# A change to a kernel

A Trainium2 kernel in Tile for eight cores. Each change is traced through the code before it is run; then its result is given, and at the end why.

## The inputs

From the reference program:

~~~python
D_MODEL = 1024
BATCH = 1
SEQ = 512
DEPTH = 1
CHUNK = 64
HEAD_DIM = 64
SWA_Q_HEADS = 8
SWA_KV_HEADS = 2
SWA_WINDOW = 128
SWA_WIN_CHUNKS = SWA_WINDOW // CHUNK
FOX_HEADS = 8
FOX_BLOCK = 128
MEM_LEN = 256
MEM_HEADS = 4
MEM_HEAD_DIM = D_MODEL // MEM_HEADS
D_FF = 2816
N_BRANCH = 2
ROPE_THETA = 10000.0
LN_EPS = 1e-5
NEG_INF = -1e30
ALPHA = (2.0 * DEPTH) ** 0.25
BETA = (8.0 * DEPTH) ** -0.25
SWA_Q = SWA_Q_HEADS * HEAD_DIM
SWA_KV = SWA_KV_HEADS * HEAD_DIM
FOX_W = FOX_HEADS * HEAD_DIM
IN_SIZES = (SWA_Q, SWA_KV, SWA_KV, FOX_W, FOX_W, FOX_W, FOX_HEADS, N_BRANCH * D_MODEL)
kernel_name = "hybrid_swa_sink_fox_macaron_deepnorm_layer"
~~~

The reference program's inputs, by name, type and shape, before any split over the cores:

~~~text
x: bfloat16 [1, 512, 1024]
mem: bfloat16 [1, 256, 1024]
ffn1_w_gate: bfloat16 [1, 1024, 2816]
ffn1_w_up: bfloat16 [1, 1024, 2816]
ffn1_w_down: bfloat16 [1, 2816, 1024]
ln1_g: bfloat16 [1, 1024]
ln1_b: bfloat16 [1, 1024]
mix_w_in: bfloat16 [1, 1024, 4360]
mix_b_gate: bfloat16 [1, 2, 1024]
mix_b_forget: bfloat16 [1, 8]
swa_sinks: bfloat16 [1, 8]
mix_w_branch_swa: bfloat16 [1, 512, 1024]
mix_w_branch_fox: bfloat16 [1, 512, 1024]
mix_w_out: bfloat16 [1, 1024, 1024]
ln2_g: bfloat16 [1, 1024]
ln2_b: bfloat16 [1, 1024]
mem_w_q: bfloat16 [1, 1024, 1024]
mem_w_k: bfloat16 [1, 1024, 1024]
mem_w_v: bfloat16 [1, 1024, 1024]
mem_w_o: bfloat16 [1, 1024, 1024]
ln3_g: bfloat16 [1, 1024]
ln3_b: bfloat16 [1, 1024]
ffn2_w_gate: bfloat16 [1, 1024, 2816]
ffn2_w_up: bfloat16 [1, 1024, 2816]
ffn2_w_down: bfloat16 [1, 2816, 1024]
ln4_g: bfloat16 [1, 1024]
ln4_b: bfloat16 [1, 1024]
~~~

## The kernel

This version passes the check below. Parts that the changes do not touch are left out, as marked.

~~~python
import numpy as np
import ml_dtypes
import concourse.bass as bass
import concourse.tile as tile
from concourse import mybir
BF = mybir.dt.bfloat16
F32 = mybir.dt.float32
ACT = mybir.ActivationFunctionType
ALU = mybir.AluOpType
AX = mybir.AxisListType
GROUP = [list(range(8))]
CORES = ("core_a", "core_b", "hbm")
ALPHA = 2.0 ** 0.25
EPS = 1e-5
NEG = -1e30
SYNC = mybir.DependencyInfo(mybir.DependencyClass.Sync, mybir.DependencyReason.DATA)
LN_SET, EXP_SET, SILU_SET = "natural_log_exp_and_others", "exp_and_others", "silu_and_others"
def input_shard_spec():
    return {
        "ffn1_w_gate": (None, None, CORES),
        "ffn1_w_up": (None, None, CORES),
        "ffn1_w_down": (None, CORES, None),
        "ffn2_w_gate": (None, None, CORES),
        "ffn2_w_up": (None, None, CORES),
        "ffn2_w_down": (None, CORES, None),
        "mem_w_k": (None, None, CORES),
        "mem_w_v": (None, None, CORES),
    }
def _constants():
    bf = ml_dtypes.bfloat16
    pos = np.arange(512, dtype=np.float64)
    inv = 10000.0 ** (-np.arange(32, dtype=np.float64) / 32)
    ang = pos[None, :] * np.tile(inv, 2)[:, None]
    rope = np.tile(np.stack([np.cos(ang), np.sin(ang)], axis=1), (2, 1, 1)).astype(bf)
    ident = np.eye(128)
    rot = np.zeros((128, 128))
    for m in range(128):
        if m % 64 < 32:
            rot[m + 32, m] = -1.0
        else:
            rot[m - 32, m] = 1.0
    causal = np.where(np.arange(128)[None, :] <= np.arange(128)[:, None], 0.0, NEG)
    q, k = np.arange(128)[:, None] // 64, np.arange(192)[None, :] // 64 - 1
    band = np.where((k <= q) & (k >= q - 1), 0.0, NEG)
    first = np.where(band[:, 64:] == 0.0, 0.0, NEG)
    res = []
    for a in (ALPHA, 2 * ALPHA):
        h = np.float64(bf(a))
        res += [ident * h, ident * np.float64(bf(a - h))]
    mats = np.concatenate([ident, rot, causal, band, first] + res, axis=1).astype(bf)
    pick = np.zeros((8, 40, 128))
    for c in range(8):
        pick[c, c::32, :] = -8.0
    return rope, mats, pick.astype(bf)
def kernel(tc, ins, outs):
    nc = tc.nc
    out = outs[0]
    pid = nc.partition_id()
    rope_np, mats_np, pick_np = _constants()
    rope_d = nc.inline_tensor(rope_np, name="rope_table")
    mats_d = nc.inline_tensor(mats_np, name="mats_table")
    pick_d = nc.inline_tensor(pick_np, name="pick_table")
    V, S, T, G = nc.vector, nc.scalar, nc.tensor, nc.gpsimd
    def after(dma, inst):
        tc.add_manual_dep(dma.ins, inst.ins.name, SYNC, reason="keep the DMA queues short")
    E = mybir.EngineType
    with tc.sbuf_pool(name="sb", bufs=1) as sb, tc.psum_pool(name="ps", bufs=1) as ps, \
            tc.manual_schedule(engines={E.PE, E.Activation, E.DVE, E.SP}):
        def bank(name="pb", dt=F32, cols=512):
            return ps.tile([128, cols], dt, tag="pb", bufs=8, name=name)
        xx = sb.tile([128, 2, 4, 1024], BF, tag="xx", name="xx")
        xtok = xx[:, 0]
        mats = sb.tile([128, mats_np.shape[1]], BF, name="mats")
        def load_x(t):
            nc.sync.dma_start(out=xtok[:, t, :], in_=ins["x"][0, t * 128:(t + 1) * 128, :])
        S.dma_start(out=mats[:, 0:128], in_=mats_d[:, 0:128])
        load_x(0)
        load_x(1)
        ident, rotm, causal = mats[:, 0:128], mats[:, 128:256], mats[:, 256:384]
        band, first = mats[:, 384:576], mats[:, 576:704]
        alpha1 = [mats[:, 704 + 128 * i:832 + 128 * i] for i in range(2)]
        alpha2 = [mats[:, 960 + 128 * i:1088 + 128 * i] for i in range(2)]
        def load_ffn(n, between=lambda: None):
            wg = sb.tile([128, 8, 352], BF, tag="wg", name=f"wg{n}")
            wu = sb.tile([128, 8, 352], BF, tag="wu", name=f"wu{n}")
            wd = sb.tile([128, 3, 1024], BF, tag="wd", name=f"wd{n}")
            for hf in range(2):
                for w, k in ((wg, "gate"), (wu, "up")):
                    nc.sync.dma_start(out=w[:, 4 * hf:4 * hf + 4, :], in_=ins[f"ffn{n}_w_{k}"][0].rearrange("(k p) f -> p k f", p=128)[:, 4 * hf:4 * hf + 4, :])
                if hf == 0:
                    between()
            d = ins[f"ffn{n}_w_down"]
            nc.sync.dma_start(out=wd[:, 0:2, :], in_=d[0, 0:256, :].rearrange("(k p) f -> p k f", p=128))
            nc.sync.dma_start(out=wd[0:96, 2, :], in_=d[0, 256:352, :])
            return wg, wu, wd
        def load_x_rest():
            load_x(2)
            load_x(3)
        wg1, wu1, wd1 = load_ffn(1, load_x_rest)
        vrow = sb.tile([80, 128], BF, name="vrow")
        NV = ["ln1_g", "ln1_b", "ln2_g", "ln2_b", "ln3_g", "ln3_b", "ln4_g", "ln4_b"]
        for i, n in enumerate(NV):
            G.dma_start(out=vrow[8 * i:8 * i + 8, :], in_=ins[n][0].rearrange("(k p) -> k p", p=128))
        bfor = sb.tile([8, 1], BF, name="bfor")
        G.dma_start(out=bfor[:], in_=ins["mix_b_forget"].rearrange("o h -> h o"))
        for i in range(2):
            G.dma_start(out=vrow[64 + i:65 + i, :], in_=ins["mix_b_gate"][0, i].rearrange("(k p) -> k p", p=128)[bass.ds(pid, 1), :])
        sinkb = sb.tile([128, 1], BF, name="sinkb")
        G.dma_start(out=sinkb[:], in_=ins["swa_sinks"][0:1, bass.ds(pid, 1)].partition_broadcast(128))
        pick = sb.tile([40, 128], BF, name="pick")
        G.dma_start(out=pick[:], in_=pick_d[bass.ds(pid, 1), :, :].rearrange("o h m -> h (o m)"))
        w_in = ins["mix_w_in"][0].rearrange("(k p) f -> p k f", p=128)
        wmix = sb.tile([128, 8, 3, 2, 64], BF, name="wmix")
        kvh = (pid >> 2) * 64
        for j, cols in enumerate(((768 + 64 * pid, 1280 + 64 * pid), (64 * pid, 512 + kvh), (1792 + 64 * pid, 640 + kvh))):
            for b in range(2):
                nc.sync.dma_start(out=wmix[:, :, j, b, :], in_=w_in[:, :, bass.ds(cols[b], 64)])
        wfor = sb.tile([128, 8, 8], BF, name="wfor")
        nc.sync.dma_start(out=wfor[:], in_=w_in[:, :, 2304:2312])
        nc.sync.dma_start(out=mats[:, 128:], in_=mats_d[:, 128:])
        rope = sb.tile([128, 2, 512], BF, name="rope")
        memtok = sb.tile([128, 2, 1024], BF, tag="memtok", name="memtok")
        nc.sync.dma_start(out=memtok[:], in_=ins["mem"][0].rearrange("(m p) d -> p m d", p=128))
        memw = sb.tile([128, 2, 8, 128], BF, tag="memw", name="memw")
        for i, k in enumerate(("mem_w_k", "mem_w_v")):
            nc.sync.dma_start(out=memw[:, i], in_=ins[k][0].rearrange("(p k) f -> p k f", k=8))
        wgt = sb.tile([128, 8, 2, 128], BF, name="wgt")
        memT = sb.tile([128, 8, 256], BF, tag="memT", name="memT")
        wbr = sb.tile([128, 8, 1024], BF, name="wbr")
        wbr_fox = ins["mix_w_branch_fox"][0].rearrange("(h p) f -> p h f", p=64)
        nc.sync.dma_start(out=wbr[0:64, 0:4], in_=wbr_fox[:, 0:4])
        nc.sync.dma_start(out=rope[:], in_=rope_d[:, :, :])
        wbr_swa = ins["mix_w_branch_swa"][0].rearrange("(h p) f -> p h f", p=64)
        warm = sb.tile([128, 512], BF, name="warm")
        V.memset(warm[:], 0.0)
        ones = sb.tile([128, 128], BF, name="ones")
        V.memset(ones[:], 1.0 / 1024)
        one8 = sb.tile([8, 1], F32, name="one8")
        V.memset(one8[:], 1.0)
        eps1 = sb.tile([128, 1], F32, name="eps1")
        V.memset(eps1[:], EPS)
        eps4 = sb.tile([128, 1], F32, name="eps4")
        V.memset(eps4[:], 4 * EPS)
        psb = sb.tile([128, 4, 256], BF, name="psb")
        G.memset(psb[:], 0.0)
        fsend = sb.tile([40, 68], BF, name="fsend")
        G.memset(fsend[:], 0.0)
        pp = sb.tile([40, 8], BF, name="pp")
        G.memset(pp[:], 0.0)
        vf1 = sb.tile([128, 4, 65], BF, name="vf1")
        vs1 = sb.tile([128, 4, 65], BF, name="vs1")
        vsp = sb.tile([128, 4, 65], BF, name="vsp")
# ... lines 153 to 155 left out
        def spin(n):
            p = bank("pw")
            for i in range(n):
                T.matmul(p[:], warm[:, 0:128], warm[:], start=True, stop=True)
        S.preload_act_table_set(SILU_SET)
        spin(5)
        xT = xx[:, 1].rearrange("p a b -> p (a b)").rearrange("p (k t) -> p k t", k=8)
        def transpose_x(t, pk):
            for k in range(8):
                T.transpose(pk[k // 4][:, k % 4 * 128:k % 4 * 128 + 128], xtok[:, t, k * 128:(k + 1) * 128], ident)
            S.copy(xT[:, 0:4, t * 128:(t + 1) * 128], pk[0][:, 0:512].rearrange("p (k t) -> p k t", k=4))
            V.tensor_copy(xT[:, 4:8, t * 128:(t + 1) * 128], pk[1][:, 0:512].rearrange("p (k t) -> p k t", k=4))
        for t in range(2):
            transpose_x(t, [bank("xtp", BF), bank("xtp", BF)])
        xlate = [bank("xtp", BF, 1024) for _ in range(2)]
        xown = sb.tile([128, 8, 64], BF, name="xown")
        def late_x(t):
            transpose_x(t, [xlate[i][:, 512 * (t - 2):512 * (t - 1)] for i in range(2)])
        def ffn_hidden(xin, wg, wu, n, early):
            h = sb.tile([128, 3, 512], BF, tag="h", name=f"h{n}")
            w2 = (wg, wu)
            pa, pb = bank("pga"), bank("pgb")
            acc = [[bank("pgu") for i in range(2)] for f in range(2)]
            def part(f, i, kk, t0=0, t1=512):
                for k in kk:
                    T.matmul(acc[f][i][:, t0:t1], w2[i][:, k, f * 128:f * 128 + 128], xin(k, t0, t1), start=k == 0 and t0 == 0, stop=k == 7, skip_group_check=True)
            def part64(kk, t0=0, t1=512):
                for k in kk:
                    for i in range(2):
                        T.matmul(pa[64 * i:64 * i + 64, t0:t1], w2[i][:, k, 256:320], xin(k, t0, t1), start=k == 0 and t0 == 0, stop=k == 7, skip_group_check=True)
            def part32(kk):
                for k in kk:
                    for j in range(2):
                        for i in range(2):
                            r = 64 * j + 32 * i
                            T.matmul(pb[r:r + 32, 0:256], w2[i][:, k, 320:352], xin(k, 256 * j, 256 * j + 256), start=k == 0, stop=k == 7, tile_position=(0, r))
            def silu():
                return sb.tile([128, 512], F32, tag="silu", bufs=2, name="silu")
            def glu(f):
                s = silu()
                S.activation(s[:], acc[f][0][:], ACT.Silu)
                V.scalar_tensor_tensor(out=h[:, f, :], in0=s[:], scalar=0.5, in1=acc[f][1][:], op0=ALU.mult, op1=ALU.mult)
            early(part, part64, part32)
            kk = range(4, 8)
            part64(kk)
            part32(kk)
            s = silu()
            S.activation(s[64:128, :], pa[0:64, :], ACT.Silu)
            V.scalar_tensor_tensor(out=h[0:64, 2, :], in0=s[64:128, :], scalar=0.5, in1=pa[64:128, :], op0=ALU.mult, op1=ALU.mult)
            s = silu()
            for j in range(2):
                g, u = slice(64 * j, 64 * j + 32), slice(64 * j + 32, 64 * j + 64)
                S.activation(s[u, 0:256], pb[g, 0:256], ACT.Silu)
                V.scalar_tensor_tensor(out=h[64:96, 2, 256 * j:256 * j + 256], in0=s[u, 0:256], scalar=0.5, in1=pb[u, 0:256], op0=ALU.mult, op1=ALU.mult)
            for f in range(2):
                for i in range(2):
                    part(f, i, kk)
                glu(f)
            S.preload_act_table_set(LN_SET)
            return h
        FT = [128, 128, 96]
        FORDER = [0, 2, 1]
        PIECES = [(0, 4), (4, 6), (6, 7), (7, 8)]
        def ffn_down(h, wd, n):
            send = [sb.tile([128, 8, (b - a) * 64], BF, tag=f"ys{i}", name=f"ys{i}") for i, (a, b) in enumerate(PIECES)]
            recv = [sb.tile([128, 8, (b - a) * 64], BF, tag=f"yr{i}", name=f"yr{i}") for i, (a, b) in enumerate(PIECES)]
            for i, (a, b) in enumerate(PIECES):
                banks = {}
                stagger = FORDER[:2] if i == 0 else []
                for dt in range(a, b) if i == 0 else ():
                    banks[dt] = bank("pd")
                    for f in stagger:
                        w = FT[f]
                        T.matmul(banks[dt][:], wd[0:w, f, dt * 128:(dt + 1) * 128], h[0:w, f, :], start=f == 0, stop=False)
                for dt in range(a, b):
                    dst = send[i][:, :, (dt - a) * 64:(dt - a + 1) * 64]
                    view = lambda p: p.rearrange("p (s t) -> p s t", t=64)
                    if dt < 7:
                        p = banks[dt] if i == 0 else bank("pd")
                        for f in FORDER[len(stagger):]:
                            w = FT[f]
                            T.matmul(p[:], wd[0:w, f, dt * 128:(dt + 1) * 128], h[0:w, f, :], start=f == 0, stop=f == 1)
                        if dt % 2:
                            S.copy(dst, view(p[:]))
                        else:
                            V.tensor_copy(dst, view(p[:]))
                    else:
                        for c in range(2):
                            p = bank("pd")
                            for f in FORDER:
                                w = FT[f]
                                T.matmul(p[:, 0:256], wd[0:w, f, dt * 128:(dt + 1) * 128], h[0:w, f, 256 * c:256 * c + 256], start=f == 0, stop=f == 1)
                            if c:
                                fin = V.tensor_copy(dst[:, 4:8], view(p[:, 0:256]))
                            else:
                                S.copy(dst[:, 0:4], view(p[:, 0:256]))
            with tc.collective(replica_groups=GROUP, shared_outs=[y[:] for y in recv], sems=len(PIECES)) as cc:
                for i in range(len(PIECES)):
                    inc = cc.remote_dma_broadcast_einops(recv[i][:], send[i][:], remote_sem=cc.sems[i], rearrange="R p S f -> S p R f")
                    cc.wait_inc(cc.sems[i], inc, acquire=[recv[i][:]])
            return recv, fin
        THIRDS = [(0, 2), (2, 4), (4, 8)]
        def layer_norm(parts, zpart, vi, eps, name, pieces, on_piece=lambda a, b, x: None, fill=lambda: spin(8), act_fill=lambda: None, vec_fill=lambda: None):
            z = sb.tile([128, 8, 64], F32, tag="z", name="z")
            zb = sb.tile([128, 8, 2, 64], BF, tag="zb", name="zb")
            pst, pmean = bank("pst"), bank("pmean")
            src = []
            for i, (a, b) in enumerate(parts):
# ... lines 264 to 266 left out
                if b == 8:
                    V.tensor_tensor(out=zb[:, a:b, 1, :], in0=zb[:, a:b, 0, :], in1=zb[:, a:b, 0, :], op=ALU.mult)
                else:
                    S.activation(zb[:, a:b, 1, :], zb[:, a:b, 0, :], ACT.Square)
            for a, b in parts:
                for k in range(a, b):
                    T.matmul(pmean[:, 0:64], ones[:], zb[:, k, 0, :], start=k == 0, stop=k == 7)
                    T.matmul(pst[:, 0:128], ones[:], zb[:, k].rearrange("p a t -> p (a t)"), start=k == 0, stop=k == 7)
            fill()
            msq = sb.tile([128, 64], F32, tag="msq", name="msq")
            S.activation(msq[:], pmean[:, 0:64], ACT.Square)
            act_fill()
            mean = sb.tile([128, 64], F32, tag="mean", name="mean")
            V.tensor_copy(mean[:], pst[:, 0:64])
            xo = sb.tile([128, 8, 64], BF, name=name)
            u = sb.tile([128, 8, 64], BF, tag="lnu", name="lnu")
            var = sb.tile([128, 64], F32, tag="var", name="var")
            V.tensor_tensor(out=var[:], in0=pst[:, 64:128], in1=msq[:], op=ALU.subtract)
            V.tensor_scalar(out=var[:], in0=var[:], scalar1=0.0, scalar2=None, op0=ALU.max)
            rstd = sb.tile([128, 64], F32, tag="rstd", name="rstd")
            S.activation(rstd[:], var[:], ACT.Ln, bias=eps[:])
            S.activation(rstd[:], rstd[:], ACT.Exp, scale=-0.5)
            def rep(t, n):
                return t[:].unsqueeze(1).to_broadcast([128, n, 64])
            def center(a, b):
                for c, d, p in src:
                    e, f = max(a, c), min(b, d)
                    if e < f:
                        V.tensor_tensor(out=z[:, e:f], in0=p[:, e - c:f - c], in1=rep(mean, f - e), op=ALU.subtract)
                        yield
            def gain(a, b):
                V.tensor_tensor(out=z[:, a:b], in0=z[:, a:b], in1=vrep[:, vi, a:b], op=ALU.mult)
            def scale(a, b):
                V.tensor_tensor(out=u[:, a:b], in0=z[:, a:b], in1=rep(rstd, b - a), op=ALU.mult)
            def shift(a, b):
                fin = V.tensor_tensor(out=xo[:, a:b], in0=u[:, a:b], in1=vrep[:, vi + 1, a:b], op=ALU.add)
                on_piece(a, b, xo)
                return fin
            def chain(a, b):
                yield from center(a, b)
                for f in (gain, scale, shift):
                    last = f(a, b)
                    yield last
            first, *others = [chain(*p) for p in pieces]
            for n, fin in enumerate(first):
                if n == 1:
                    vec_fill()
            lead, tail = others if len(others) == 2 else (iter(()), others[0])
            for fin in lead:
                next(tail, None)
            for fin in tail:
                pass
            return xo, fin
        def ffn_residual(xres, recv):
            banks = {}
            for a, b in PIECES:
                banks[a] = bank("pr")
                for i in range(2):
                    T.matmul(banks[a][:, 0:(b - a) * 64], alpha1[i], xres[:, a:b].rearrange("p a t -> p (a t)"), start=i == 0, stop=False)
            def zpart(a, b):
                p = banks[a][:, 0:(b - a) * 64]
                y = recv[PIECES.index((a, b))]
                for r in range(8):
                    T.matmul(p, ident, y[:, r, :], start=False, stop=r == 7)
                return p
            return zpart
        def gather(cc, xg, xo):
            for (a, b), sem, g in zip(THIRDS, cc.sems, xg):
                inc = cc.remote_dma_broadcast_einops(g.rearrange("p r a t -> p r (a t)"), xo[:, a:b].rearrange("p a t -> p (a t)"),
                                                     remote_sem=sem, repeat="R p f -> S p R f")
                cc.wait_inc(sem, inc, acquire=[g])
        def gathered(name):
            g = sb.tile([128, 8 * 8 * 64], BF, tag="xg", name=name)
            views = [g[:, 512 * a:512 * b].rearrange("p (r a t) -> p r a t", r=8, a=b - a) for a, b in THIRDS]
            def rows(k, t0=0, t1=512):
                i = [a <= k < b for a, b in THIRDS].index(True)
                return views[i][:, t0 // 64:t1 // 64, k - THIRDS[i][0], :]
            def core(k, r):
                i = [a <= k < b for a, b in THIRDS].index(True)
                return views[i][:, r, k - THIRDS[i][0], :]
            return g, views, rows, core
        def vectors():
            vp = bank("vp", BF)
            T.transpose(vp[:, 0:66], vrow[0:66, :], ident[0:66, 0:66])
            vec = sb.tile([128, 66], F32, name="vec")
            V.tensor_copy(vec[:], vp[:, 0:66])
            bgh = sb.tile([128, 2], F32, name="bgh")
            V.tensor_scalar(out=bgh[:], in0=vec[:, 64:66], scalar1=0.5, scalar2=None, op0=ALU.mult)
            vrep = sb.tile([128, 8, 8, 64], BF, name="vrep")
            for i in range(8):
                G.tensor_copy(vrep[:, i], vec[:, 8 * i:8 * i + 8].unsqueeze(2).to_broadcast([128, 8, 64]))
            sink = sb.tile([128, 1], F32, name="sink")
            V.tensor_copy(sink[:], sinkb[:])
            nsink = sb.tile([128, 1], F32, name="nsink")
            V.tensor_scalar(out=nsink[:], in0=sinkb[:], scalar1=-1.0, scalar2=None, op0=ALU.mult)
            bfor32 = sb.tile([8, 1], F32, name="bfor32")
            V.tensor_copy(bfor32[:], bfor[:])
            return vec, bgh, vrep, sink, nsink, bfor32
        def early1(part, part64, part32):
            kk = range(4)
            def both(t0, t1):
                for i in range(2):
                    for f in range(2):
                        part(f, i, kk, t0, t1)
            both(0, 256)
            late_x(2)
            part64(kk, 0, 256)
            late_x(3)
            V.tensor_copy(xown[:], xT[:, :, bass.ds(pid * 64, 64)])
            both(256, 384)
            both(384, 512)
            part64(kk, 256, 512)
            part32(kk)
        h1 = ffn_hidden(lambda k, t0, t1: xT[:, k, t0:t1], wg1, wu1, 1, early1)
        vec, bgh, vrep, sink, nsink, bfor32 = vectors()
        yrecv, y_last = ffn_down(h1, wd1, 1)
        for i in range(2):
            d = nc.sync.dma_start(out=wgt[:, :, i, :], in_=w_in[:, :, bass.ds(2312 + 1024 * i + 128 * pid, 128)])
            if not i:
                after(d, y_last)
        nc.sync.dma_start(out=wbr[0:64, 4:8], in_=wbr_fox[:, 4:8])
        nc.sync.dma_start(out=wbr[64:128, 0:2], in_=wbr_swa[:, 0:2])
        kvs = sb.tile([128, 512], BF, name="kvs")
        memb = {}
        def memory_transposes():
            for k in range(0, 8, 2):
                p = memb[k] = bank("mtp", BF)
                for kk in range(2):
                    for m in range(2):
                        T.transpose(p[:, (2 * kk + m) * 128:(2 * kk + m + 1) * 128], memtok[:, m, bass.ds(k + kk, 128, 8)], ident)
        def memory_copy(e, k):
            e(memT[:, k:k + 2, :].rearrange("p a m -> p (a m)"), memb[k][:])
        resid1 = ffn_residual(xown, yrecv)
        x1, x1_last = layer_norm(PIECES, resid1, 0, eps1, "x1", THIRDS, fill=memory_transposes,
                                 act_fill=lambda: memory_copy(S.copy, 0), vec_fill=lambda: memory_copy(V.tensor_copy, 2))
        memory_copy(S.copy, 4)
        memory_copy(S.copy, 6)
        pkv, pv2 = bank("pkv"), bank("pv2")
        for k in range(8):
            T.matmul(pkv[:, 0:256], memw[:, 0, k, :], memT[:, k, :], start=k == 0, stop=k == 7)
            for m in range(2):
                T.matmul(pv2[:, m * 128:(m + 1) * 128], memT[:, k, m * 128:(m + 1) * 128], memw[:, 1, k, :], start=k == 0 and m == 0, stop=k == 7, skip_group_check=True)
        S.copy(kvs[:, 0:256], pkv[:, 0:256])
        kvs_last = V.tensor_copy(kvs[:, 256:512], pv2[:, 0:256])
        x1g, x1v, x1r, x1c = gathered("x1g")
        fg = sb.tile([40, 8, 68], BF, name="fg")
        kvm = sb.tile([128, 8, 512], BF, name="kvm")
        with tc.collective(replica_groups=GROUP, shared_outs=[x1g[:], fg[:], kvm[:]], sems=5) as cc:
            gather(cc, x1v, x1)
            lo, hi = slice(0, 64), slice(64, 128)
            pB, pQ, pK = bank("pB"), bank("pQ"), bank("pK")
            def project(p, j, kk):
                for k in kk:
                    T.matmul(p[:], wmix[:, k, j].rearrange("p a d -> p (a d)"), x1r(k), start=k == 0, stop=k == 7)
            def project_fox(kk):
                for k in kk:
                    T.matmul(pQ[lo, :], wmix[:, k, 0, 0, :], x1r(k), start=k == 0, stop=k == 7)
                    T.matmul(pK[hi, :], wmix[:, k, 0, 1, :], x1r(k), start=k == 0, stop=k == 7)
            def values(kk):
                for k in kk:
                    for r in range(8):
                        T.matmul(pV[64 * (r % 2):64 * (r % 2) + 64, r // 2 * 128:r // 2 * 128 + 128], x1c(k, r), wmix[:, k, 2].rearrange("p a d -> p (a d)"),
                                 start=k == 0 and r < 2, stop=k == 7, skip_group_check=True)
            project_fox(range(2))
            project(pB, 1, range(2))
            pf = bank("pf")
            for k in range(8):
                T.matmul(pf[0:8, 0:64], wfor[:, k, :], x1[:, k, :], start=k == 0, stop=k == 7)
            fz = sb.tile([8, 64], F32, name="fz")
            fa = sb.tile([8, 64], F32, name="fa")
            S.activation(fa[:], pf[0:8, 0:64], ACT.Abs, bias=bfor32[:])
            S.activation(fa[:], fa[:], ACT.Exp, scale=-1.0)
            S.activation(fa[:], fa[:], ACT.Ln, bias=1.0)
            V.tensor_scalar(out=fz[:], in0=pf[0:8, 0:64], scalar1=bfor32[:], scalar2=None, op0=ALU.add)
            fl = sb.tile([8, 64], F32, name="fl")
            V.scalar_tensor_tensor(out=fl[:], in0=fz[:], scalar=0.0, in1=fa[:], op0=ALU.min, op1=ALU.subtract)
            V.tensor_tensor_scan(out=fz[:], data0=one8[:].to_broadcast([8, 64]), data1=fl[:], initial=0.0, op0=ALU.mult, op1=ALU.add)
            V.tensor_copy(fsend[0:8, 0:64], fz[:])
            V.tensor_tensor(out=fsend[32:40, 0:64], in0=fz[:], in1=fsend[0:8, 0:64], op=ALU.subtract)
            fsend_last = V.tensor_tensor(out=fsend[0:8, 64:65], in0=fz[:, 63:64], in1=fsend[0:8, 63:64], op=ALU.subtract)
            S.preload_act_table_set(EXP_SET)
            pc, prot, pV = bank("pc"), bank("prot"), bank("pV")
            project_fox(range(2, 4))
            project(pB, 1, range(2, 4))
            values(range(2))
            inc = cc.remote_dma_broadcast_einops(fg[:], fsend[:], remote_sem=cc.sems[3], repeat="R p f -> S p R f")
            cc.wait_inc(cc.sems[3], inc, acquire=[fg[:]])
            inc = cc.remote_dma_broadcast_einops(kvm[:], kvs[:], remote_sem=cc.sems[4], repeat="R p f -> S p R f")
            cc.wait_inc(cc.sems[4], inc, acquire=[kvm[:]])
        project_fox(range(4, 8))
        project(pB, 1, range(4, 8))
        qf = sb.tile([64, 512], BF, name="qf")
        kf = sb.tile([64, 512], BF, name="kf")
        S.copy(qf[:], pQ[lo, :])
        S.copy(kf[:], pK[hi, :])
        tot = sb.tile([8, 8], F32, name="tot")
        V.tensor_tensor(out=tot[:], in0=fg[0:8, :, 63], in1=fg[0:8, :, 64], op=ALU.add)
        pre = sb.tile([8, 9], F32, name="pre")
        V.tensor_tensor_scan(out=pre[:, 1:9], data0=one8[:].to_broadcast([8, 8]), data1=tot[:], initial=0.0, op0=ALU.mult, op1=ALU.add)
        V.tensor_copy(pp[0:8, 1:8], pre[:, 1:8])
        V.tensor_tensor(out=pp[32:40, 1:8], in0=pre[:, 1:8], in1=pp[0:8, 1:8], op=ALU.subtract)
        braw = sb.tile([128, 512], BF, name="braw")
# ... lines 469 to 472 left out
        ra = sb.tile([128, 512], F32, tag="silu", bufs=2, name="ra")
        V.tensor_tensor(out=ra[:], in0=pB[:], in1=rope[:, 0, :], op=ALU.mult)
        crep = sb.tile([128, 512], F32, tag="crep", name="crep")
        crep_last = S.copy(crep[:], pc[:])
        wout = sb.tile([128, 8, 1024], BF, tag="xx", name="wout")
        src = ins["mix_w_out"][0].rearrange("(k p) f -> p k f", p=128)
        after(nc.sync.dma_start(out=wbr[64:128, 2:8], in_=wbr_swa[:, 2:8]), fsend_last)
        after(nc.sync.dma_start(out=wout[:, 0:4], in_=src[:, 0:4]), crep_last)
        wqo = sb.tile([128, 2, 8, 1024], BF, name="wqo")
        wq_src, wo_src = [ins[n][0].rearrange("(k p) f -> p k f", p=128) for n in ("mem_w_q", "mem_w_o")]
        def softmax(i, pscore, cols, n, mask, nm, init, dst):
            tt = sb.tile([128, 512], F32, tag="tt", bufs=4, name="tt")
            V.tensor_tensor_reduce(out=tt[:, 0:n], in0=pscore[:, cols:cols + n], in1=mask, scale=-0.125, scalar=init, op0=ALU.add, op1=ALU.min, accum_out=nm[:, i:i + 1])
            S.activation(dst, tt[:, 0:n], ACT.Exp, scale=-1.0, bias=nm[:, i:i + 1])
        nmf = sb.tile([128, 4], F32, name="nmf")
        pj = [sb.tile([128, 128 * (i + 1)], BF, name=f"pj{i}") for i in range(4)]
        def fox_scores(i):
            p = bank("psf")
            qi = slice(128 * i, 128 * i + 128)
            if i:
                T.matmul(p[:, 0:128 * i], qf[:, qi], kf[:, 0:128 * i], start=True, stop=True)
            T.matmul(p[:, qi], qf[:, qi], kf[:, qi], start=True, stop=False)
            T.matmul(p[:, qi], ident, causal, start=False, stop=True)
            return p
        def fox_exp(i, p):
            n = 128 * (i + 1)
            softmax(i, p, 0, n, crep[:, 0:n], nmf, 3e38, pj[i][:])
        def fox_transpose(p, i, c):
            for t in range(i + 1):
                T.transpose(p[:, c + 128 * t:c + 128 * t + 128], pj[i][:, 128 * t:128 * t + 128], ident)
        def fox_values(i, p, ptj):
            for t in range(i + 1):
                T.matmul(p[:, i % 2, 0, :], ptj[:, 128 * t:128 * t + 128], vf1[:, t, :], start=t == 0, stop=t == i)
        def swa_transpose(h, p):
            for i in (2 * h, 2 * h + 1):
                for b in range(2):
                    T.transpose(p[:, 256 * (i % 2) + 128 * b:256 * (i % 2) + 128 * b + 128], psb[:, i, 128 * b:128 * b + 128], ident)
        def swa_values(i, p, ptj):
            c = 256 * (i % 2)
            for b, v in enumerate((vsp[:, max(i - 1, 0), :], vs1[:, i, :])):
                T.matmul(p[:, i % 2, 1, :], ptj[:, c + 128 * b:c + 128 * b + 128], v, start=b == 0, stop=b == 1)
        ot = sb.tile([128, 512], BF, name="ot")
        osb = sb.tile([128, 4, 2, 64], BF, name="osb")
        inv = sb.tile([128, 2, 2, 2], F32, name="inv")
        def normalise(p, h):
            V.reciprocal(inv[:, h], p[:, :, :, 64])
            V.tensor_tensor(out=osb[:, 2 * h:2 * h + 2].rearrange("p i j d -> p (i j) d"), in0=p[:, :, :, 0:64].rearrange("p i j d -> p (i j) d"),
                            in1=inv[:, h].rearrange("p i j -> p (i j)").unsqueeze(2).to_broadcast([128, 4, 64]), op=ALU.mult)
        def features(h):
            p = bank("pot", BF)
            for i in range(2):
                T.transpose(p[:, 128 * i:128 * i + 128], osb[:, 2 * h + i].rearrange("p j d -> p (j d)"), ident)
            return V.tensor_copy(ot[:, 256 * h:256 * h + 256], p[:, 0:256])
        gsend = sb.tile([128, 2, 8, 64], BF, tag="memtok", name="gsend")
        def gate_matmuls(p, b, kk):
            for k in kk:
                T.matmul(p[:], wgt[:, k, b, :], x1r(k), start=k == 0, stop=k == 7)
        rb = sb.tile([128, 512], F32, tag="silu", bufs=2, name="rb")
        qr = sb.tile([64, 512], BF, name="qr")
        kr = sb.tile([64, 512], BF, name="kr")
# ... lines 533 to 539 left out
        V.tensor_tensor(out=rb[:], in0=prot[:], in1=rope[:, 1, :], op=ALU.mult)
        G.tensor_tensor(out=qr[:], in0=ra[lo, :], in1=rb[lo, :], op=ALU.add)
# ... lines 542 to 544 left out
        after(nc.sync.dma_start(out=wout[:, 4:8], in_=src[:, 4:8]), kr_last)
        values(range(2, 8))
        pv4 = pV[:].rearrange("p (t d) -> p t d", t=4)
        nms = sb.tile([128, 4], F32, name="nms")
# ... lines 549 to 558 left out
        t32 = sb.tile([128, 896], BF, name="t32")
        t10 = sb.tile([128, 384], BF, name="t10")
        u0 = sb.tile([128, 512], BF, name="u0")
        u1 = sb.tile([128, 512], BF, name="u1")
# ... lines 563 to 601 left out
        gr = sb.tile([128, 2, 8, 64], BF, tag="memT", name="gr")
        oh = sb.tile([128, 8, 64], BF, name="oh")
        with tc.collective(replica_groups=GROUP, shared_outs=[gr[:], oh[:]], sems=3) as cc:
            for i, (dst, src) in enumerate(((gr[:, 0], gsend[:, 0]), (oh[:], ot[:].rearrange("p (s t) -> p s t", s=8)), (gr[:, 1], gsend[:, 1]))):
                inc = cc.remote_dma_broadcast_einops(dst, src, remote_sem=cc.sems[i], rearrange="R p S f -> S p R f")
                cc.wait_inc(cc.sems[i], inc, acquire=[dst])
        m1 = sb.tile([128, 8, 64], F32, tag="silu", bufs=2, name="m1")
        m2 = sb.tile([128, 8, 64], F32, tag="silu", bufs=2, name="m2")
        mT = sb.tile([128, 8, 64], BF, name="mT")
# ... lines 611 to 618 left out
        def gated(c, b, m):
            sl = slice(4 * c, 4 * c + 4)
            V.scalar_tensor_tensor(out=m[:, sl], in0=gr[:, b, sl, :], scalar=1.0, in1=pbr[c][b][:, 0:256].rearrange("p (a t) -> p a t", a=4), op0=ALU.add, op1=ALU.mult)
        gated(0, 0, m1)
        gated(1, 0, m1)
        for c in range(2):
            gated(c, 1, m2)
            sl = slice(4 * c, 4 * c + 4)
            V.tensor_tensor(out=mT[:, sl], in0=m1[:, sl], in1=m2[:, sl], op=ALU.add)
        for i, w in enumerate((wq_src, wo_src)):
            for a, b in ((0, 2), (2, 4), (4, 8)):
                d = nc.sync.dma_start(out=wqo[:, i, a:b], in_=w[:, a:b])
                if not i and a < 4:
                    after(d, gate_last if a else ot_last)
        wg2, wu2, wd2 = load_ffn(2)
        HALVES = [(0, 4), (4, 8)]
        def dense(xin, w, name, res=None):
            banks = [bank(name), bank(name)]
            if res:
                for c in range(2):
                    for i in range(2):
                        T.matmul(banks[c][:, 0:256], res[0][i], res[1][:, 4 * c:4 * c + 4].rearrange("p a t -> p (a t)"), start=i == 0, stop=False, skip_group_check=True)
            for kh in range(2):
                for c in range(2):
                    for dt in range(4):
                        for k in range(4 * kh, 4 * kh + 4):
                            T.matmul(banks[c][:, dt * 64:(dt + 1) * 64], w[:, k, (4 * c + dt) * 128:(4 * c + dt + 1) * 128], xin[:, k, :],
                                     start=k == 0 and dt == 0 and not res, stop=k == 7, skip_group_check=True)
            return banks
        def dense_residual(xres, diag, xin, w, name):
            banks = dense(xin, w, name, (diag, xres))
            return lambda a, b: banks[a // 4][:, 0:256]
        x2, _ = layer_norm(HALVES, dense_residual(x1, alpha2, mT, wout, "pout"), 2, eps4, "x2", HALVES)
        qm = sb.tile([128, 8, 64], BF, name="qm")
        pqm = dense(x2, wqo[:, 0], "pqm")
        S.activation(qm[:, 0:4].rearrange("p a t -> p (a t)"), pqm[0][:, 0:256], ACT.Copy, scale=1.0 / 16)
        V.tensor_scalar(out=qm[:, 4:8].rearrange("p a t -> p (a t)"), in0=pqm[1][:, 0:256], scalar1=1.0 / 16, scalar2=None, op0=ALU.mult)
        mm = sb.tile([128, 2], F32, name="mm")
        ml = sb.tile([128, 2], F32, name="ml")
        pm = sb.tile([128, 2, 256], BF, name="pm")
        pmt = sb.tile([128, 2, 2, 128], BF, name="pmt")
        pom = [bank("pom0"), bank("pom1")]
        om = sb.tile([128, 8, 64], BF, name="om")
        psm = [bank("psm0"), bank("psm1")]
        ptm = [bank("ptm0", BF), bank("ptm1", BF)]
        for a in range(2):
            for i in range(2):
                for hf in range(2):
                    T.matmul(psm[a][64 * hf:64 * hf + 64, 0:256], qm[:, 4 * a + 2 * hf + i, :], kvm[:, 4 * a + 2 * hf + i, 0:256], start=i == 0, stop=i == 1)
            V.tensor_reduce(out=mm[:, a:a + 1], in_=psm[a][:, 0:256], axis=AX.X, op=ALU.max, negate=True)
            S.activation(pm[:, a, :], psm[a][:, 0:256], ACT.Exp, bias=mm[:, a:a + 1], accum_out=ml[:, a:a + 1])
        for a in range(2):
            V.reciprocal(ml[:, a:a + 1], ml[:, a:a + 1])
            V.tensor_scalar(out=pm[:, a, :], in0=pm[:, a, :], scalar1=ml[:, a:a + 1], scalar2=None, op0=ALU.mult)
            for m in range(2):
                T.transpose(ptm[a][:, m * 128:(m + 1) * 128], pm[:, a, 128 * m:128 * m + 128], ident)
            if a:
                S.copy(pmt[:, a].rearrange("p m q -> p (m q)"), ptm[a][:, 0:256])
            else:
                V.tensor_copy(pmt[:, a].rearrange("p m q -> p (m q)"), ptm[a][:, 0:256])
        for a in range(2):
# ... lines 680 to 685 left out
            if a:
                S.copy(om[:, 4:8].rearrange("p a t -> p (a t)"), pom[a][:, 0:256])
            else:
                V.tensor_copy(om[:, 0:4].rearrange("p a t -> p (a t)"), pom[a][:, 0:256])
        x3, _ = layer_norm(HALVES, dense_residual(x2, alpha1, om, wqo[:, 1], "pwo"), 4, eps1, "x3", THIRDS)
        x3g, x3v, x3r, _ = gathered("x3g")
        with tc.collective(replica_groups=GROUP, shared_outs=[x3g[:]], sems=3) as cc:
            gather(cc, x3v, x3)
        S.preload_act_table_set(SILU_SET)
        spin(4)
        def early2(part, part64, part32):
            for kk in (range(2), range(2, 4)):
                for f in range(2):
                    for i in range(2):
                        part(f, i, kk)
                part64(kk)
                part32(kk)
        h2 = ffn_hidden(x3r, wg2, wu2, 2, early2)
        y2recv, _ = ffn_down(h2, wd2, 2)
        x4t = sb.tile([64, 2, 512], BF, tag="memw", name="x4t")
        def to_tokens(a, b, x):
            c = a // 4
            p = bank("px", BF)
            for i in range(4):
                T.transpose(p[0:64, 128 * i:128 * i + 128], x[:, 4 * c + i, :], ident)
            if c:
                V.tensor_copy(x4t[:, c, :], p[0:64, :])
            else:
                S.copy(x4t[:, c, :], p[0:64, :])
        layer_norm(PIECES, ffn_residual(x3, y2recv), 6, eps1, "x4", HALVES, to_tokens)
        ogt = sb.tile([64, 2, 8, 512], BF, tag="xx", name="og")
        og = [ogt[:, i] for i in range(2)]
        with tc.collective(replica_groups=GROUP, shared_outs=[ogt[:]], sems=2) as cc:
            for hf in range(2):
                inc = cc.remote_dma_broadcast_einops(og[hf], x4t[:, hf, :], remote_sem=cc.sems[hf], repeat="R p f -> S p R f")
                cc.wait_inc(cc.sems[hf], inc, acquire=[og[hf]])
        for hf in range(2):
            nc.sync.dma_start(out=out[0].rearrange("(r p) f -> p r f", r=8)[:, :, 512 * hf:512 * hf + 512], in_=og[hf])
~~~

## The check

Each version is built for the chip and then run in the instruction-level simulator with its race detector on. The run must end, and the outputs must be finite and agree with the reference within bounds. A version can fail by a data race, a semaphore race, a deadlock, NaN or inf, wrong values, a read of memory that it has not written, or a refusal by the build. The simulator fills memory that was never written with NaN and refuses most reads of bytes that still belong to an earlier tile. Tile gives a tile its slot at its first write; tiles of one tag take their slots in the order in which the code first writes them, while other ready work may be reordered; a deadlock over slots is found when the kernel is built.

## Change 1, to the kernel above

~~~diff
--- before.py
+++ after.py
@@ -3,6 +3,7 @@
 import concourse.bass as bass
 import concourse.tile as tile
 from concourse import mybir
+from concourse.libnrt import PhysicalAddress, get_dma_mask_from_physical, logical_to_physical_core_id
 BF = mybir.dt.bfloat16
 F32 = mybir.dt.float32
 ACT = mybir.ActivationFunctionType
@@ -47,7 +48,8 @@
     for a in (ALPHA, 2 * ALPHA):
         h = np.float64(bf(a))
         res += [ident * h, ident * np.float64(bf(a - h))]
-    mats = np.concatenate([ident, rot, causal, band, first] + res, axis=1).astype(bf)
+    pair = (np.arange(128)[:, None] % 64 == np.arange(128)[None, :] % 64) / 1024
+    mats = np.concatenate([ident, rot, causal, band, first] + res + [pair], axis=1).astype(bf)
     pick = np.zeros((8, 40, 128))
     for c in range(8):
         pick[c, c::32, :] = -8.0
@@ -97,16 +99,20 @@
             load_x(2)
             load_x(3)
         wg1, wu1, wd1 = load_ffn(1, load_x_rest)
-        vrow = sb.tile([80, 128], BF, name="vrow")
-        NV = ["ln1_g", "ln1_b", "ln2_g", "ln2_b", "ln3_g", "ln3_b", "ln4_g", "ln4_b"]
+        vrow = sb.tile([50, 128], BF, name="vrow")
+        NV = ["ln1_g", "ln1_b", "ln2_g", "ln2_b", "ln3_g", "ln3_b"]
         for i, n in enumerate(NV):
             G.dma_start(out=vrow[8 * i:8 * i + 8, :], in_=ins[n][0].rearrange("(k p) -> k p", p=128))
         bfor = sb.tile([8, 1], BF, name="bfor")
         G.dma_start(out=bfor[:], in_=ins["mix_b_forget"].rearrange("o h -> h o"))
         for i in range(2):
-            G.dma_start(out=vrow[64 + i:65 + i, :], in_=ins["mix_b_gate"][0, i].rearrange("(k p) -> k p", p=128)[bass.ds(pid, 1), :])
+            G.dma_start(out=vrow[48 + i:49 + i, :], in_=ins["mix_b_gate"][0, i].rearrange("(k p) -> k p", p=128)[bass.ds(pid, 1), :])
         sinkb = sb.tile([128, 1], BF, name="sinkb")
         G.dma_start(out=sinkb[:], in_=ins["swa_sinks"][0:1, bass.ds(pid, 1)].partition_broadcast(128))
+        gb4 = sb.tile([128, 2, 512], BF, name="gb4")
+        for i, n in enumerate(("ln4_g", "ln4_b")):
+            for hf in range(2):
+                G.dma_start(out=gb4[64 * hf:64 * hf + 64, i, :], in_=ins[n][0:1, 512 * hf:512 * hf + 512].partition_broadcast(64))
         pick = sb.tile([40, 128], BF, name="pick")
         G.dma_start(out=pick[:], in_=pick_d[bass.ds(pid, 1), :, :].rearrange("o h m -> h (o m)"))
         w_in = ins["mix_w_in"][0].rearrange("(k p) f -> p k f", p=128)
@@ -347,21 +353,23 @@
             return g, views, rows, core
         def vectors():
             vp = bank("vp", BF)
-            T.transpose(vp[:, 0:66], vrow[0:66, :], ident[0:66, 0:66])
-            vec = sb.tile([128, 66], F32, name="vec")
-            V.tensor_copy(vec[:], vp[:, 0:66])
+            T.transpose(vp[:, 0:50], vrow[0:50, :], ident[0:50, 0:50])
+            vec = sb.tile([128, 50], F32, name="vec")
+            V.tensor_copy(vec[:], vp[:, 0:50])
             bgh = sb.tile([128, 2], F32, name="bgh")
-            V.tensor_scalar(out=bgh[:], in0=vec[:, 64:66], scalar1=0.5, scalar2=None, op0=ALU.mult)
-            vrep = sb.tile([128, 8, 8, 64], BF, name="vrep")
-            for i in range(8):
+            V.tensor_scalar(out=bgh[:], in0=vec[:, 48:50], scalar1=0.5, scalar2=None, op0=ALU.mult)
+            vrep = sb.tile([128, 6, 8, 64], BF, name="vrep")
+            for i in range(6):
                 G.tensor_copy(vrep[:, i], vec[:, 8 * i:8 * i + 8].unsqueeze(2).to_broadcast([128, 8, 64]))
+            pair = sb.tile([128, 128], F32, name="pair")
+            V.tensor_copy(pair[:], mats[:, 1216:1344])
             sink = sb.tile([128, 1], F32, name="sink")
             V.tensor_copy(sink[:], sinkb[:])
             nsink = sb.tile([128, 1], F32, name="nsink")
             V.tensor_scalar(out=nsink[:], in0=sinkb[:], scalar1=-1.0, scalar2=None, op0=ALU.mult)
             bfor32 = sb.tile([8, 1], F32, name="bfor32")
             V.tensor_copy(bfor32[:], bfor[:])
-            return vec, bgh, vrep, sink, nsink, bfor32
+            return bgh, vrep, pair, sink, nsink, bfor32
         def early1(part, part64, part32):
             kk = range(4)
             def both(t0, t1):
@@ -378,7 +386,7 @@
             part64(kk, 256, 512)
             part32(kk)
         h1 = ffn_hidden(lambda k, t0, t1: xT[:, k, t0:t1], wg1, wu1, 1, early1)
-        vec, bgh, vrep, sink, nsink, bfor32 = vectors()
+        bgh, vrep, pair, sink, nsink, bfor32 = vectors()
         yrecv, y_last = ffn_down(h1, wd1, 1)
         for i in range(2):
             d = nc.sync.dma_start(out=wgt[:, :, i, :], in_=w_in[:, :, bass.ds(2312 + 1024 * i + 128 * pid, 128)])
@@ -701,23 +709,89 @@
                 part64(kk)
                 part32(kk)
         h2 = ffn_hidden(x3r, wg2, wu2, 2, early2)
-        y2recv, _ = ffn_down(h2, wd2, 2)
-        x4t = sb.tile([64, 2, 512], BF, tag="memw", name="x4t")
-        def to_tokens(a, b, x):
-            c = a // 4
-            p = bank("px", BF)
-            for i in range(4):
-                T.transpose(p[0:64, 128 * i:128 * i + 128], x[:, 4 * c + i, :], ident)
-            if c:
-                V.tensor_copy(x4t[:, c, :], p[0:64, :])
-            else:
-                S.copy(x4t[:, c, :], p[0:64, :])
-        layer_norm(PIECES, ffn_residual(x3, y2recv), 6, eps1, "x4", HALVES, to_tokens)
-        ogt = sb.tile([64, 2, 8, 512], BF, tag="xx", name="og")
-        og = [ogt[:, i] for i in range(2)]
-        with tc.collective(replica_groups=GROUP, shared_outs=[ogt[:]], sems=2) as cc:
-            for hf in range(2):
-                inc = cc.remote_dma_broadcast_einops(og[hf], x4t[:, hf, :], remote_sem=cc.sems[hf], repeat="R p f -> S p R f")
-                cc.wait_inc(cc.sems[hf], inc, acquire=[og[hf]])
-        for hf in range(2):
-            nc.sync.dma_start(out=out[0].rearrange("(r p) f -> p r f", r=8)[:, :, 512 * hf:512 * hf + 512], in_=og[hf])
+        og = sb.tile([128, 2, 8, 256], BF, tag="xx", name="og")
+        for c in range(2):
+            G.memset(og[:, c], 0.0)
+        COLS = [(64 * a, 64 * b) for a, b in PIECES]
+        send = [sb.tile([128, 8, b - a], BF, tag=f"ys{i}", name=f"zs{i}") for i, (a, b) in enumerate(COLS)]
+        recv = [sb.tile([128, 8, b - a], BF, tag=f"yr{i}", name=f"zr{i}") for i, (a, b) in enumerate(COLS)]
+        for i, (a, b) in enumerate(COLS):
+            n = b - a
+            per = 4 if i == 3 else 512 // n
+            banks = [bank("pt") for _ in range(8 // per)]
+            def partial(j, ff):
+                for s in range(per):
+                    for f in ff:
+                        w = FT[f]
+                        for hf in range(2):
+                            T.matmul(banks[j][64 * hf:64 * hf + 64, s * n:s * n + n], h2[0:w, f, 64 * (per * j + s):64 * (per * j + s) + 64], wd2[0:w, f, 512 * hf + a:512 * hf + b],
+                                     start=f == 0 and s == 0, stop=f == 1, skip_group_check=True)
+            if i == 0:
+                for j in range(len(banks)):
+                    partial(j, FORDER[:2])
+            for j, p in enumerate(banks):
+                partial(j, FORDER[2:] if i == 0 else FORDER)
+                src, dst = p[:, 0:per * n].rearrange("p (s f) -> p s f", f=n), send[i][:, per * j:per * j + per, :]
+                if (j + (i == 3)) % 2:
+                    S.copy(dst, src)
+                else:
+                    V.tensor_copy(dst, src)
+        with tc.collective(replica_groups=GROUP, shared_outs=[y[:] for y in recv], sems=len(COLS)) as cc:
+            for i in range(len(COLS)):
+                inc = cc.remote_dma_broadcast_einops(recv[i][:], send[i][:], remote_sem=cc.sems[i], rearrange="R p S f -> S p R f")
+                cc.wait_inc(cc.sems[i], inc, acquire=[recv[i][:]])
+        pz = [bank("pz") for _ in COLS]
+        for (a, b), p in zip(COLS, pz):
+            for j in range(a // 128, (b + 127) // 128):
+                c0, c1 = max(a, 128 * j), min(b, 128 * j + 128)
+                for i in range(2):
+                    for hf in range(2):
+                        T.matmul(p[64 * hf:64 * hf + 64, c0 - a:c1 - a], x3[:, 4 * hf + j, :], alpha1[i][:, c0 - 128 * j:c1 - 128 * j],
+                                 start=i == 0 and c0 == a, stop=False, skip_group_check=True)
+        stat = sb.tile([128, 4, 2], F32, name="stat")
+        junk = sb.tile([128, 256], BF, name="junk")
+        pst = bank("pst")
+        for i, ((a, b), p) in enumerate(zip(COLS, pz)):
+            for r in range(8):
+                T.matmul(p[:, 0:b - a], ident, recv[i][:, r, :], start=False, stop=r == 7, skip_group_check=True)
+            V.tensor_reduce(out=stat[:, i, 0:1], in_=p[:, 0:b - a], axis=AX.X, op=ALU.add)
+            S.activation(junk[:, 0:b - a], p[:, 0:b - a], ACT.Square, accum_out=stat[:, i, 1:2])
+        for i in range(4):
+            T.matmul(pst[:, 0:2], pair[:], stat[:, i, :], start=i == 0, stop=i == 3)
+        ms = sb.tile([128, 2], F32, name="ms")
+        V.tensor_copy(ms[:], pst[:, 0:2])
+        nvar = sb.tile([128, 1], F32, name="nvar")
+        V.scalar_tensor_tensor(out=nvar[:], in0=ms[:, 0:1], scalar=ms[:, 0:1], in1=ms[:, 1:2], op0=ALU.mult, op1=ALU.subtract)
+        V.tensor_scalar(out=nvar[:], in0=nvar[:], scalar1=0.0, scalar2=None, op0=ALU.min)
+        rs = sb.tile([128, 1], F32, name="rs")
+        S.activation(rs[:], nvar[:], ACT.Ln, scale=-1.0, bias=eps1[:])
+        S.activation(rs[:], rs[:], ACT.Exp, scale=-0.5)
+        zn = sb.tile([128, 512], F32, tag="z", name="zn")
+        x4 = sb.tile([128, 512], BF, tag="memw", name="x4")
+        nb = sb.tile([128, 1], F32, name="nb")
+        V.tensor_scalar(out=zn[:, 0:256], in0=pz[0][:, 0:256], scalar1=ms[:, 0:1], scalar2=rs[:], op0=ALU.subtract, op1=ALU.mult)
+        V.tensor_scalar(out=nb[:], in0=ms[:, 0:1], scalar1=rs[:], scalar2=-1.0, op0=ALU.mult, op1=ALU.mult)
+        for (a, b), p in zip(COLS[1:], pz[1:]):
+            S.activation(zn[:, a:b], p[:, 0:b - a], ACT.Identity, scale=rs[:], bias=nb[:])
+        for c in range(2):
+            sl = slice(256 * c, 256 * c + 256)
+            V.tensor_tensor(out=zn[:, sl], in0=zn[:, sl], in1=gb4[:, 0, sl], op=ALU.mult)
+            V.tensor_tensor(out=x4[:, sl], in0=zn[:, sl], in1=gb4[:, 1, sl], op=ALU.add)
+        with tc.collective(replica_groups=GROUP, shared_outs=[og[:]], sems=2) as cc:
+            for arm in tc.SwitchCoreId([mybir.EngineType.Pool], n=256):
+                rank = arm.logical % 8
+                def route(r):
+                    return logical_to_physical_core_id(arm.logical - rank + r, arm.node_id_4)
+                here, there = route(rank), route(0)
+                at = PhysicalAddress.from_phys(there, node_id=arm.node_id_4)
+                for c in range(2):
+                    cc.remote_dma(og[:, c, rank, :], x4[:, 256 * c:256 * c + 256], remote_sem=cc.sems[c], pid=at.pnc, routing_id=at.rid,
+                                  dma_engine_mask=get_dma_mask_from_physical(here, there))
+                if rank == 0:
+                    for c in range(2):
+                        total = sum(bin(get_dma_mask_from_physical(route(r), there)).count("1") for r in range(8))
+                        cc.wait_inc(cc.sems[c], total, acquire=[og[:, c]])
+        rows = out[0].rearrange("(r t) (h f) -> h t r f", t=64, h=2)
+        for c in range(2):
+            for hf, e in ((0, nc.sync), (1, S)):
+                e.dma_start(out=rows[hf][:, :, 256 * c:256 * c + 256], in_=og[64 * hf:64 * hf + 64, c])
~~~

### Trace

1. The hunks, in order.
   - The import adds `PhysicalAddress`, `get_dma_mask_from_physical` and `logical_to_physical_core_id`.
   - `_constants` appends `pair`, so `mats` grows by 128 columns.
   - `vrow` shrinks to 50 rows, the gate biases move to rows 48 and 49, and `gb4` [128, 2, 512] is added.
   - `vectors()` uses 50 columns, `vrep` has 6 entries, a float32 `pair` is added, and `vec` is no longer returned.
   - The tail drops the second `ffn_down`, the fourth `layer_norm` and the final all-gather. It adds token-major partials (banks `pt`; tags `ys`, `yr`), `pz`, `stat`, `pst`, `zn` (tag `z`), `x4` (tag `memw`), `og` (tag `xx`), and a gather to rank 0 on two semaphores.

2. Constant offsets. The old width is 128+128+128+192+128+512 = 1216, so `mats[:, 1216:1344]` is exactly `pair`. Its bytes come from `mats[:, 128:]`, a DMA queued before `vectors()` with no dependence on it. The value 1/1024 is exact in bf16.

3. `vrow`. Rows 8*0 to 8*5+7 = 47 take six vectors, and rows 48 and 49 the gates, so all 50 rows are written before the transpose. Remaining `layer_norm` calls use vi = 0, 2 and 4, so `vrep` is indexed at most at 5. Whether an omitted line reads `vec` cannot be seen; no printed line outside `vectors()` does.

4. `gb4`. `ins[n][0:1, 512 * hf:512 * hf + 512].partition_broadcast(64)` has the form of the `sinkb` load, whose [1,1] source fits a [128,1] tile; here [1,512] gives [64,512]. Four DMAs fill both halves and both vectors. Space: `gb4` adds 2048 bytes, `mats` 256, `pair` 512, `junk` 512, plus a few small tiles; `vrep` gives back 2048 and the old `x4` 1024. Growth is a few hundred bytes.

5. Do the partials survive sharing a bank? For i=0, n=256, per=2, four banks. At s=0, f=0, the two `hf` matmuls have start set, on partitions 0–63 and 64–127. The Trainium skill's PSUM page says such a matmul clears the bits of the whole bank on the quadrants it writes. At s=1, f=0 there is no start, bits in columns 256–511 are clear, so it overwrites; f=2 and later f=1 add. No second start occurs in that bank. For i=1, per=4 and two banks; i=2, per=8 and one bank; i=3, per=4 and two banks, `p[:, 0:256]`. Each has one start per half, issued first. The two halves are column tiles with every row range starting at 0, so they are not different row tiles.

6. Shapes. Stationary `h2[0:w, f, 64 tokens]` gives 64 output rows; moving `wd2` gives n columns. Block index per*j+s runs 0–7. For f=2, w=96, and rows 0–95 of `h` and `wd` are written. `send[i]` is [128, 8, n], filled in blocks of per; `ys` and `yr` keep their old sizes 256, 128, 64 and 64.

7. Bank slots. Nine `pt` tiles, then four `pz`, then `pst`. Each `pt` is freed by a copy that follows its matmuls. The early four need only h[0] and h[2]; at that point `acc[1]` holds two banks, so six are held. Later, four `pz` and one `pst` make five of eight. No cycle appears.

8. Residual. `x3[:, 4 * hf + j, :]` against `alpha1[i][:, c0 - 128 * j:c1 - 128 * j]` puts feature 512*hf + c at column c-a. First piece: j=0 starts both halves, j=1 finds clear bits and overwrites, i=1 adds. Middle piece (256,384): j=2. Last piece (448,512): j=3, slice 64:128, start because c0==a. The identity matmuls over r=0..7 then add `recv`, which the semaphore acquisition covers.

9. Statistics. `tensor_reduce` on Vector and `Square` on Scalar both read `p`; could they collide in the bank? Tile serializes two engines on one bank of a tensor. `accum_out` and `stat` are float32. All eight `stat` columns are written. `pair` and `stat` are both float32, which matmul accepts by loading its own weights. The product sums rows m and m+64, giving mean and mean square over 1024.

10. Sign of the variance. `nvar` = mean*mean - mean square = -var, clamped by min 0; Ln with scale -1 and eps, then Exp with -0.5, gives 1/sqrt(var+eps). Piece 0 is (p-mean)*rs; the others are p*rs + nb with nb = -mean*rs, the same. `gb4` rows follow `hf`. All 512 columns of `zn` and `x4` are written before the send. Each Vector op reads at most one PSUM tensor.

11. `og`. Its 8192 bytes fit the 16384 of tag `xx`; `wout` is last read by the `pout` matmuls, earlier in code. The memsets write both c halves, so all bytes exist on every core. Can a peer's data land before the memset on rank 0? `shared_outs=[og[:]]` opens the collective on `og` after the memset in code order, and peers' sends belong to that collective; this carries the order.

12. The gather. Rank r writes `og[:, c, r, :]`, disjoint over r, 128 partitions by 256. Each c has its own semaphore, which only the eight senders raise. Rank 0 waits for the popcounts of all eight masks, each computed with the same arguments as the sender's `dma_engine_mask`. The skill's DMA page says each participating engine posts one increment after its data; that agrees with a popcount if every masked engine is used. A smaller actual count would hang, but no printed line shows one. No subset of senders reaches the total.

13. Other ranks. They do not wait, and their final DMAs read the zeros from the memset, so that is defined memory. Their `out` then holds zeros. Is that wrong values? It is if each core's output is compared. The old kernel wrote a full `out` on every core; nothing printed says which copy is judged. This remains open; the explicit memset fits a design where rank 0 delivers the result.

14. Final DMAs. `rows[hf]` is [64, 8, 512], sliced to 256, against `og[64 * hf:64 * hf + 64, c]`, [64, 8, 256]. Token 64*r+t and feature 512*hf+256*c+f agree with the sender. They follow `acquire=[og[:, c]]` on rank 0. The four regions are disjoint.

15. Weighing. Arithmetic, bits, slots and shapes close. Two open risks remain: the mask count (hang) and zeros on ranks 1–7 (wrong values). The riskiest new access is the final read of `og`, closed on rank 0 by `cc.wait_inc(cc.sems[c], total, acquire=[og[:, c]])` and elsewhere by `G.memset(og[:, c], 0.0)`. The forecast is a pass, with wrong values the likeliest alternative.

Verdict before the run: it passes the check (chance of passing: 69 in 100).

### Result

The version passed the check.

## Why change 1 passed

A near version read memory that it had not written, or went out of bounds:

~~~text
concourse.bass_interp.WorkerFailure: Worker process crashed during simulation: 2 (exit code 1), 3 (exit code 1), 4 (exit code 1), 5 (exit code 1), 6 (exit code 1), 7 (exit code 1), 8 (exit code 1)
Worker 2 raised RuntimeError: Attempt to read data for sbuf tensor og_1902 (id: 157) accessed memory that's potentially conflicting with
- wout_727 (line 485, id: 78)
(The other workers' errors are in this exception's `raised`, and on stderr.)
~~~

From that version to this one:

~~~diff
--- before.py
+++ after.py
@@ -710,4 +710,7 @@
                 part32(kk)
         h2 = ffn_hidden(x3r, wg2, wu2, 2, early2)
+        og = sb.tile([128, 2, 8, 256], BF, tag="xx", name="og")
+        for c in range(2):
+            G.memset(og[:, c], 0.0)
         COLS = [(64 * a, 64 * b) for a, b in PIECES]
         send = [sb.tile([128, 8, b - a], BF, tag=f"ys{i}", name=f"zs{i}") for i, (a, b) in enumerate(COLS)]
@@ -775,5 +778,4 @@
             V.tensor_tensor(out=zn[:, sl], in0=zn[:, sl], in1=gb4[:, 0, sl], op=ALU.mult)
             V.tensor_tensor(out=x4[:, sl], in0=zn[:, sl], in1=gb4[:, 1, sl], op=ALU.add)
-        og = sb.tile([128, 2, 8, 256], BF, tag="xx", name="og")
         with tc.collective(replica_groups=GROUP, shared_outs=[og[:]], sems=2) as cc:
             for arm in tc.SwitchCoreId([mybir.EngineType.Pool], n=256):
~~~

The riskiest place is the ownership of `og` on the seven cores that receive nothing. It has tag `xx`, the slot of `wout`, and a tile gets its slot at its first write.

Only rank 0 is sent data and only rank 0's arms declare `cc.wait_inc(cc.sems[c], total, acquire=[og[:, c]])`. Yet every core executes the final `e.dma_start(out=rows[hf]..., in_=og[64 * hf:64 * hf + 64, c])`.

The near version differs in having no memset and in creating `og` only just before the collective. Its workers 2 to 8 crashed; worker 2, the one printed, was refused a read of `og` because the bytes still conflicted with `wout`. Worker 1 is not listed, which likely is rank 0, whose bytes the peers write. So the message supplies the rule that decides the case: without a local write the bytes still counted as `wout`'s.

`G.memset(og[:, c], 0.0)` for both c covers all 128 partitions and 2·8·256 columns, so each core owns and fills `og` before it reads. It stands before the collective that lists `shared_outs=[og[:]]`, so it precedes the peers' data in code order.

Ranks 1 to 7 then store zeros; the check accepted this. On rank 0 the announced total holds the reads until all eight sends have landed.

On a chip. No chip run of this version is shown, and a pass in the simulator leaves that open.

The trace in hindsight. Step 11 decided it with step 13: the memsets write every byte of `og`, so the other ranks' stores read defined memory. The near run confirms that removing them fails.

Step 7 is right in "at that point `acc[1]` holds two banks, so six are held". `FORDER[:2]` is 0 and 2, so once h[0] and h[2] exist the first four `pt` banks may be held beside the two of `acc[1]`.

Step 13 is false in "They do not wait". The final reads stand after the join of the arms, so on every core they wait for the largest total over the arms, and the join pads the count up to it where an arm announced none. Its conclusion, that ranks 1 to 7 read the zeros of the memset, is unaffected.

Steps 11 and 12 rested partly on a guess, that `shared_outs` orders peers' data after the memset and that every masked engine posts one increment. The result settles both for the simulator, and step 13's doubt: zeros on ranks 1 to 7 are accepted. Step 3's unseen use of `vec` is settled too.

To carry over. When an all-gather becomes a gather to one core, check on each core that receives nothing whether it still reads the destination tile, and whether a local write gave that tile its slot and contents first.
